# A change to a kernel

A Trainium2 kernel in raw Bass. Each change is traced through the code before it is run; then its result is given, and at the end why.

## The inputs

From the reference program:

~~~python
D_MODEL = 1024
BATCH = 1
SEQ = 512
DEPTH = 1
N_META = 16
EPS = 1e-6
ATT_HEADS = 8
ATT_HEAD_DIM = 64
ATT_WIDTH = ATT_HEADS * ATT_HEAD_DIM
Q_BLOCK = 128
HGRN_HEADS = 8
HGRN_K = 128
HGRN_V = 128
HGRN_KEY_WIDTH = HGRN_HEADS * HGRN_K
HGRN_WIDTH = HGRN_HEADS * HGRN_V
HGRN_CHUNK = 64
N_GROUPS = 4
EXPERTS_PER_GROUP = 8
N_EXPERTS = N_GROUPS * EXPERTS_PER_GROUP
TOP_K = 2
EXPERT_FF = 512
MOE_BLOCK = 128
IN_SIZES = (ATT_WIDTH, ATT_WIDTH, ATT_WIDTH, ATT_HEADS, HGRN_KEY_WIDTH, HGRN_KEY_WIDTH, HGRN_WIDTH, HGRN_WIDTH, D_MODEL, D_MODEL)
IN_WIDTH = sum(IN_SIZES)
D_FF = 2816
FOURIER_GROUPS = 8
FOURIER_GROUP_DIM = 64
D_FOURIER = FOURIER_GROUPS * FOURIER_GROUP_DIM
D_SCONV = 512
SCONV_WIDTH = 3
DN_HEADS = 4
DN_HEAD_DIM = 128
D_DN = DN_HEADS * DN_HEAD_DIM
DN_CONV_WIDTH = 3
CHUNK = 64
N_BRANCH = 3
PROJ_SIZES = (D_FOURIER, 3 * D_SCONV, 3 * D_DN, D_DN, 2 * DN_HEADS, 2 * DN_HEADS, N_BRANCH * D_MODEL)
_drawn_inputs = setup_inputs
def setup_inputs(seed=0):
    out = dict(first_inputs(seed))
    for name, value in second_inputs(seed + 1).items():
        if name != "x":
            out[name + "_2"] = value
    return out
def setup_inputs(seed=0):
    import zlib
    import numpy as np
    out = dict(_drawn_inputs(seed))
    spreads = {}
    factors = {'hgrn_norm_w': 3.416, 'b_router_group': 6.093, 'b_router_expert': 4.662, 'dn_norm_2': 3.91}
    for name, (base, spread) in spreads.items():
        noise = np.random.default_rng([zlib.crc32(name.encode()), seed]).standard_normal(out[name].shape)
        drawn = base * np.exp(spread * noise) if base else spread * noise
        out[name] = jnp.asarray(drawn.astype(out[name].dtype))
    for name, factor in factors.items():
        out[name] = (out[name] * factor).astype(out[name].dtype)
    return out
~~~

## The kernel

This version passes the check below. Parts that the changes do not touch are left out, as marked.

~~~python
from contextlib import ExitStack
import numpy as np
import concourse.bass as bass
from concourse import mybir
F32 = mybir.dt.float32
F32R = mybir.dt.float32r
I32 = mybir.dt.int32
U32 = mybir.dt.uint32
ALU = mybir.AluOpType
ACT = mybir.ActivationFunctionType
AX = mybir.AxisListType.X
MUL, ADD, SUB, MAX = ALU.mult, ALU.add, ALU.subtract, ALU.max
D, NM, S, L = 1024, 16, 512, 528
HF = 264
FF, NE, EFF = 2816, 32, 512
# ... lines 16 to 22 stand in the diff
SLOT = 2048
NSLOT = 4
BIG = 1e30
SETS = {"log": "natural_log_exp_and_others", "exp": "exp_and_others", "sigmoid": "sigmoid_and_others",
        "silu": "silu_and_others"}
HOLDS = {ACT.Ln: ("log",), ACT.Exp: ("log", "exp"), ACT.Tanh: ("exp", "sigmoid", "silu"), ACT.Sigmoid: ("sigmoid",),
         ACT.Silu: ("silu",)}
VECW = {"mix": 8, "lb": 16, "hn": 1, "ffn": 8, "fin": 8, "g": 48, "sc": 12, "dc": 36, "dn": 1, "fb": 1, "al": 8,
        "dt": 8, "rb": 36}
CONW = {"id": 128, "u": 128, "ui": 128, "li": 128, "tri": 128, "mf": 128, "mb": 128, "lv": 7 * 64, "rst": L, "io": 64,
        "tok": 4}
def offsets(widths):
    at, n = {}, 0
    for name, w in widths.items():
        at[name] = n
        n += w
    return at, n
VEC, NVEC = offsets(VECW)
CON, NCON = offsets(CONW)
def constants():
# ... lines 43 to 82 left out
    return {"con": c, "lv2": np.ascontiguousarray(lv2[:, :, :, :C2]).reshape(128, -1), "dft": full.reshape(len(FOLD), 128, 2 * LF), "dfs": small}
# ... lines 84 to 92 left out
    def at(self, n):
        return self.sem, self.base + n
    def last(self):
        return self.sem, self.base + self.n
class Signals:
    def __init__(self, nc):
        self.nc, self.idle, self.open, self.count = nc, {}, [], 0
    def take(self, engine, name):
        idle = self.idle.setdefault(engine, [])
        if idle:
            sem, base = idle.pop(0)
# ... lines 104 to 107 left out
        self.open.append(s)
# ... lines 109 to 117 left out
    def dma(self, name):
        return self.take("dma", name)
    def pdma(self, name):
        return self.take("pdma", name)
    def close(self, kept=()):
        for s in self.open:
            if s not in kept:
                self.idle[s.engine].append((s.sem, s.base + s.n))
        self.open = list(kept)
class K:
    def __init__(self, nc, a, out):
        self.nc, self.a, self.out = nc, a, out
        self.P, self.V, self.A, self.G, self.SP = nc.tensor, nc.vector, nc.scalar, nc.gpsimd, nc.sync
        self.sig = Signals(nc)
        self.ps = nc.alloc_psum_tensor("ps", [128, 8, 512], F32).ap()
        self.until = [()] * 8
        self.set = None
# ... lines 135 to 141 stand in the diff
        self.con = {n: con[:, CON[n]:CON[n] + w] for n, w in CONW.items()}
        self.vec = {n: vec[:, VEC[n]:VEC[n] + w] for n, w in VECW.items()}
        self.ident = self.con["id"]
        self.wf, self.wr = sb("wf", [128, 8, 8]), sb("wr", [128, 8, 36])
        self.hT = sb("hT", [128, 8, L])
        self.uT, self.ul = self.both("uT", [128, 8, L])
        self.sq, self.rb = sb("sq", [128, 2, L]), sb("rb", [128, L])
        self.fin, self.eps2 = sb("fing", [128, 2, 8]), sb("eps2", [128, 1])
        self.ones, self.eps, self.warm = sb("o1", [128, 128]), sb("eps", [128, 1]), sb("warm", [128, 1])
        self.vrow = nc.dram_tensor("vrow", [S, D], F32, kind="Internal").ap()
    def sb(self, name, shape, dt=F32):
        return self.nc.alloc_sbuf_tensor(name, shape, dt).ap()
    def both(self, name, shape, st=None):
        at = -(-self.nc.sbuf_base // 32) * 32
        x = st.enter_context(self.nc.sbuf_tensor(name, shape, F32)).ap() if st else self.sb(name, shape)
        return x, self.nc.alloc_sbuf_tensor_at(name + "r", shape, F32R, offset=at).ap()
    def at(self, name, shape, offset, dt=F32):
        return self.nc.alloc_sbuf_tensor_at(name, shape, dt, offset=offset).ap()
    def high(self, st, name):
        self.uh = st.enter_context(self.nc.sbuf_tensor(name, [128, 8, L], F32R)).ap()
# ... lines 162 to 170 left out
    def wide(self, b, p=128):
        return self.ps[0:p, b:b + 2, 0:HF]
    def take(self, *banks):
        for value in dict.fromkeys(v for b in banks for v in self.until[b]):
            self.P.wait_ge(*value)
# ... lines 176 to 189 left out
    def lend(self, more, rounded, *free, last=False):
        for i in range(more.shape[1]):
            self.slots.append((more[:, i, :], rounded[:, i, :]))
            sem, n = self.idle_landed.pop(0) if self.idle_landed else (
                self.nc.alloc_semaphore(f"weights{len(self.landed)}"), 0)
            self.landed.append(sem)
            self.landings.append(n)
            self.reuse.append(free)
            self.order.insert(len(self.order) if last else i, len(self.slots) - 1)
    def early(self, more, rounded, src, *free):
        for value in free:
            self.SP.wait_ge(*value)
        sem, n = self.idle_landed.pop(0) if self.idle_landed else (
            self.nc.alloc_semaphore(f"early{len(self.sent_early)}"), 0)
        self.SP.dma_start(more, src).then_inc(sem, 16)
        self.sent_early.append(((more, rounded), sem, n + 16))
    def adopt(self, *readers_done):
        place = self.sent_early.pop(0)
        self.places.append(place)
        self.loads += 1
        self.slots.append(place[0])
        self.landed.append(place[1])
        self.landings.append(place[2])
        self.reuse.append(readers_done)
        self.order.append(len(self.slots) - 1)
    def take_back(self, n):
        first = len(self.slots) - n
        self.order = [s for s in self.order if s < first]
        self.idle_landed += [(self.landed[s], self.landings[s]) for s in range(first, first + n)]
    def load(self, src, n, *readers_done):
        s = self.order.pop(0)
        self.order.append(s)
        for value in self.reuse[s]:
            self.SP.wait_ge(*value)
        self.SP.dma_start(self.slots[s][0][:, 0:n], src).then_inc(self.landed[s], 16)
        self.reuse[s] = readers_done
# ... lines 226 to 231 stand in the diff
        return self.places[i][0][1]
    def there(self, i):
        return self.places[i][1:]
    def join(self, *sigs):
        for eng in (self.P, self.V, self.A, self.G):
            for s in sigs:
                eng.wait_ge(*s.last())
def after(eng, *values):
    for sem, n in values:
        eng.wait_ge(sem, n)
def split(r0, r1):
    return [(r0, r1)] if r1 - r0 <= 512 else [(0, HF), (HF, L)]
def two(x):
    return x.rearrange("p (a c) -> p a c", a=2)
def kt(w, n=8):
    return w.rearrange("p (t c) -> p t c", t=n)
def linear(k, b, w, x, r0, r1, first=None):
    for t in range(len(w)):
        if first:
            k.P.wait_ge(*first.at(t + 1))
# ... lines 252 to 254 left out
def linear3(k, b, w, xh, xl, r0, r1, first=None, at=0):
    wh, wl = w
    n = len(wh)
    for t in range(n):
        if first:
            k.P.wait_ge(*first.at(at + t + 1))
# ... lines 261 to 265 left out
def beside3(k, parts, banks, ws, xh, xl, r0, r1, t):
    ins = []
    k.P.wait_ge(*parts.high.at(t + 1))
    for b, (wh, wl) in zip(banks, ws):
# ... lines 270 to 273 left out
    for b, (wh, wl) in zip(banks, ws):
        for j, (c0, c1) in enumerate(split(r0, r1)):
            i = k.mm(k.ps[:, b + j, 0:c1 - c0], wh[t], xl[t][:, c0:c1], False, t == 7)
        ins.append(i)
# ... lines 278 to 295 left out
class Norm:
# ... lines 297 to 330 left out
    def gathered_pe(self, before=0, behind=0):
# ... lines 332 to 341 left out
    def root_act(self, *values, sums=None):
        k, n = self.k, self.n
        src = k.wide(6) if n > 512 else k.ps[:, 6, 0:n]
# ... lines 345 to 348 left out
        k.A.activation(two(rb) if n > 512 else rb, src, ACT.Ln, bias=k.eps[:, 0:1], scale=1.0 / D).then_inc(
# ... lines 350 to 365 left out
class Entry:
    def __init__(self, k, r0, gains, y, hi, lo, ahead):
        self.k, self.r0, self.n, self.gains, self.W = k, r0, L - r0, gains, ahead
# ... lines 369 to 403 left out
    def root_act(self):
# ... lines 405 to 408 left out
        k.A.activation(two(rb) if n > 512 else rb, k.wide(6) if n > 512 else k.ps[:, 7, 0:n], ACT.Ln, bias=k.eps[:, 0:1],
# ... lines 410 to 412 left out
class Split:
    def __init__(self, k, name):
        self.k, self.place, self.size, self.before = k, [], [], {}
        self.cast, self.rest, self.used = k.sig.act("cast" + name), k.sig.dve("rest" + name), k.sig.pe("used" + name)
        self.sigs = [self.cast, self.rest, self.used]
    def load(self, src):
        k, n = self.k, src.shape[-1]
        self.place.append(k.loads)
        self.size.append(n)
        k.load(src, n, self.used.at(len(self.place)))
        return len(self.place) - 1
    def part(self, i):
        return self.k.chunk(self.place[i])[:, 0:self.size[i]]
    def halves(self, i):
        w, n = self.k.rounded(self.place[i]), self.size[i]
# ... lines 428 to 437 left out
    def ahead_act(self, i, d=2):
        j = self.cast.n
        while j <= min(i + d, len(self.place) - 1) and self.place[j] - len(self.k.order) < self.place[i]:
            self.cast_act(j)
            j += 1
        self.before[i] = j
# ... lines 444 to 452 left out
class Parts:
    def __init__(self, k, name):
        self.k, self.high, self.low = k, k.sig.act("high" + name), k.sig.dve("low" + name)
    def high_act(self, src, h, *values, scale=1.0):
        after(self.k.A, *values)
        (self.k.A.copy(h, src) if scale == 1.0 else self.k.A.mul(h, src, scale)).then_inc(self.high.next(), 1)
    def low_dve(self, src, h, l, i, *values, scale=1.0):
# ... lines 460 to 462 left out
        (V.tensor_tensor(l, src, h, SUB) if scale == 1.0 else V.scalar_tensor_tensor(
            out=l, in0=src, scalar=scale, in1=h, op0=MUL, op1=SUB)).then_inc(self.low.next(), 1)
def setup(k):
# ... lines 466 to 471 left out
    for m in range(4):
        k.SP.dma_start(k.hT[:, 2 * m:2 * m + 2, :], a["hT"][:, 2 * m:2 * m + 2, :]).then_inc(k.ld_h[m].landing(), 16)
# ... lines 474 to 505 left out
class Attention:
    TODO = [(p, j, q) for p in range(4) for j in range(2) for q in range(4)]
    def __init__(self, k, st, norm, parts, oaT):
        self.ahead = None
# ... lines 510 to 518 left out
        self.score, self.turned, self.value = sig.pe("score"), sig.pe("turned"), sig.pe("value")
# ... lines 520 to 525 left out
        self.sigs = [self.value, self.o_out, self.turn_dve]
        self.W = Split(k, "a")
        k.lend(*k.both("amore", [128, 3, SLOT], st))
        self.bank = {}
    def sp(self):
        k = self.k
        for p in range(4):
            for x in range(3):
                self.W.load(k.a["w_att"][p, :, 1024 * x:1024 * x + 1024])
# ... lines 535 to 603 left out
    def value_pe(self, n):
# ... lines 605 to 615 left out
        ins.then_inc(self.value.next(), 1)
        if n % 8 == 7:
            k.give((6,), self.o_out.at(p + 1))
    def act(self):
# ... lines 620 to 630 left out
        for n in range(len(self.TODO) + 2):
            if n < len(self.TODO):
                if n % 8 == 3 and n < 24:
                    self.project_act(n // 8 + 1)
                if n in (25, 27, 29):
                    self.ahead.cast_act((n - 25) // 2)
# ... lines 637 to 646 left out
            if n >= 2 and (n - 2) % 8 == 7:
                p = (n - 2) // 8
                A.wait_ge(*self.value.at(n - 1))
# ... lines 650 to 652 left out
    def project_act(self, p):
# ... lines 654 to 664 left out
        A.copy(two(self.vd), k.wide(self.bank["v", p])).then_inc(self.vd_out.next(), 1)
# ... lines 666 to 669 left out
    def dve(self):
# ... lines 671 to 675 left out
        V.tensor_scalar(two(f0), k.wide(self.bank["forget"], 8), k.vec["fb"][0:8, 0:1], None, ADD).then_inc(g.next(), 1)
# ... lines 677 to 687 left out
        for n in range(len(self.TODO) + 1):
            if n < len(self.TODO):
                if n % 8 == 3 and n < 24:
                    self.project_dve(n // 8 + 1)
                if n in (26, 28, 30):
                    self.ahead.rest_dve((n - 26) // 2)
                u, q, nk = n % 3, n % 4, NM + 128 * (n % 4 + 1)
                V.wait_ge(*self.score.at(n + 1))
                if n >= 3:
                    V.wait_ge(*self.value.at(n - 2))
# ... lines 698 to 710 left out
    def project_dve(self, p):
# ... lines 712 to 715 left out
        for j in range(2):
            ins = V.tensor_copy(two(self.ka[0:64, i, j, :]), k.wide(self.bank["k", p])[64 * j:64 * j + 64])
        ins.then_inc(self.k_out.next(), 1)
    def pool(self):
        k, G = self.k, self.k.G
        G.wait_ge(*self.gate_dve.at(5))
        for p in range(4):
            if p >= 2:
                G.wait_ge(*self.value.at(8 * (p - 1)))
            G.dma_start(self.ka[64:65, p % 2], self.fx[2 * p:2 * p + 2, 2, :]).then_inc(self.c_row[p % 2].landing(), 16)
class Branch:
# ... lines 727 to 733 left out
    def load(self, W, m):
        k = self.k
        self.W = W
        self.part[m] = W.load(k.a["w_oa"][m, :, 0:1024])
        self.chunk[m] = k.loads
        k.load(k.a["w_oa"][m, :, 1024:1536], 512, self.prod.at(m + 1))
# ... lines 740 to 782 left out
class Fill:
    def __init__(self):
        self.rest = []
    def __call__(self, n):
        while n and self.rest:
            if next(self.rest[0], None) is None:
                self.rest.pop(0)
            n -= 1
def load_head(k, W, part, h):
    for n in "fqvg":
        x = "qfvg".index(n)
        part[n, h] = W.load(k.a["w_hg"][h, :, 1024 * x:1024 * x + 1024])
class Hgrn:
    def __init__(self, k, st, oh, branch, W, part, ahead):
        self.k, self.oh, self.branch, self.ahead = k, oh, branch, ahead
# ... lines 798 to 833 left out
    def sp(self):
        k = self.k
        for h in range(10):
            if 0 < h < 8:
                load_head(k, self.W, self.part, h)
            for m in BESIDE[h]:
                self.branch.load(self.W, m)
# ... lines 841 to 934 left out
    def act(self):
# ... lines 936 to 941 left out
        for h in range(10):
            fill.rest += ([self.project_act(h)] if h < 8 else []) + [self.branch.act(m) for m in BESIDE[h]]
            for n in range(8 if h else 0):
                if h == 9 and n in (4, 5):
                    self.ahead.cast_act(n - 4)
# ... lines 947 to 965 left out
    def project_act(self, h):
        k, A, i, i3 = self.k, self.k.A, h % 2, h % 3
        yield from self.product_act("f", h)
        A.activation(two(self.fs), k.wide(self.bank["f", h]), ACT.Sigmoid).then_inc(self.f_sig.next(), 1)
# ... lines 970 to 983 left out
        A.copy(two(self.vd), k.wide(self.bank["v", h])).then_inc(self.vd_out.next(), 1)
# ... lines 985 to 1028 left out
    def dve(self):
# ... lines 1030 to 1047 left out
        for h in range(10):
            fill.rest += ([self.project_dve(h)] if h < 8 else []) + [self.branch.dve(m) for m in BESIDE[h]]
            for n in range(8 if h else 0):
                if h == 9 and n in (4, 5):
                    self.ahead.rest_dve(n - 4)
# ... lines 1053 to 1086 left out
    def level_dve(self, h, n):
# ... lines 1088 to 1133 left out
        src = k.ps[:, self.bank["level", h, n], 0:256].rearrange("p (c n x) -> p c n x", c=4, n=nb)
        mask = k.con["lv"][:, 64 * n:64 * n + 64].rearrange("p (n x) -> p n x", n=nb).bitcast(I32)
        for c in range(4):
            ins = V.copy_predicated(dst[:, c], mask, src[:, c])
# ... lines 1138 to 1160 left out
class MixOut:
# ... lines 1162 to 1172 left out
    def product_pe(self, i, xh, xl, r0, first, free):
# ... lines 1174 to 1176 left out
        linear3(k, b, w, tiles(xh, 8), tiles(xl, 8), r0, r0 + S, first).then_inc(self.W.used.next(), 1)
# ... lines 1178 to 1265 left out
def block1(k):
    loads = [k.ld_vec, k.ld_con, k.ld_wf, k.ld_wr]
    with ExitStack() as st:
        k.high(st, "buh")
        oaT = st.enter_context(k.nc.sbuf_tensor("oaT", [128, 4, S], F32)).ap()
        with ExitStack() as st2:
            first = FirstNorm(k)
            att = Attention(k, st2, first.n, first.parts, oaT)
# ... lines 1274 to 1276 left out
            att.ahead = W
            first.act(att.W)
            first.pe()
            first.dve(att.forget, att.W)
            att.pe()
            att.act()
            att.dve()
            att.pool()
            k.join(*att.sigs, *k.ld_h, k.ld_con)
            k.sig.close(loads + W.sigs)
        oh_at = k.nc.sbuf_base
        oh = st.enter_context(k.nc.sbuf_tensor("oh", [128, 8, S], F32)).ap()
        with ExitStack() as st2:
            branch = Branch(k, st, oaT)
            W2 = Split(k, "m1")
            rec = Hgrn(k, st2, oh, branch, W, part, W2)
            k.spill1 = k.nc.dram_tensor("hspill1", [128, 8, L], F32, kind="Internal").ap()
            k.spilled = k.sig.pdma("spilled")
# ... lines 1295 to 1308 stand in the diff
            rec.dve()
            k.join(*rec.sigs, k.spilled)
            k.sig.close(loads + W2.sigs)
        norm = Norm(k, NM, True)
        mix = MixOut(k, st, oh, oh_at, branch.gt, norm, W2)
        mix.pe()
        mix.act()
        mix.dve()
        mix.pool()
        k.join(*mix.sigs)
        k.sig.close(loads + norm.sigs + [mix.gained, mix.logits, mix.lg_out])
    return mix, [s.last() for s in mix.sigs]
class Route:
    def __init__(self, k, st, mix, nxt):
        self.k, self.mix, self.norm, self.nxt = k, mix, mix.nrm, nxt
        sb = lambda name, shape, dt=F32: st.enter_context(k.nc.sbuf_tensor(name, shape, dt)).ap()
        self.lg, self.oh = sb("lg", [128, 4, 36]), sb("roh", [128, 2, 4, 32])
        self.ee, self.e2, self.pre = sb("ree", [128, 4, 32]), sb("re2", [128, 4, 32]), sb("rpre", [128, 4, 32])
# ... lines 1327 to 1346 left out
        self.biased, self.gdiff, self.vdiff, self.both = (sig.dve(n) for n in ("biased", "gdiff", "vdiff", "both"))
# ... lines 1348 to 1354 left out
    def pe(self):
# ... lines 1356 to 1371 left out
        P.wait_ge(*self.both.at(1))
        self.bank["rank"] = b = k.pair()
        flat = lambda x: x.rearrange("p a e -> p (a e)")
        k.mm(k.ps[:, b, 0:128], k.con["u"], flat(self.e2), True, False)
        P.wait_ge(*self.summed.at(4))
        k.mm(k.ps[:, b, 32:128], k.ones, flat(self.pre[:, 0:3, :]), False, True)
# ... lines 1378 to 1454 left out
    def choose_dve(self):
# ... lines 1456 to 1504 left out
        V.tensor_tensor(e2, oh[:, 0], oh[:, 1], ADD).then_inc(self.both.next(), 1)
        V.wait_ge(*self.both.at(1))
# ... lines 1507 to 1575 left out
        over = k.ps[0:64, b + 1, NBLK:NBLK + NOV]
        V.tensor_scalar(self.more, over, -1.0, float(S), MUL, ADD).then_inc(self.given.next(), 1)
        V.tensor_scalar(self.tokens, over, -1.0, float(S), MUL, ADD).then_inc(self.given.next(), 1)
        V.tensor_copy(self.gates, k.ps[:, b + 1, 0:NBLK]).then_inc(self.given.next(), 1)
        self.nxt.meta_dve()
        V.tensor_tensor(self.cmp, end[0:1].unsqueeze(1).to_broadcast([1, NOV, 32]),
                        iota[0:1, 0:NOV].unsqueeze(2).to_broadcast([1, NOV, 32]), ALU.is_le).then_inc(s.next(), 1)
        V.wait_ge(*s.last())
        V.tensor_reduce(self.ovf, self.cmp, AX, ADD).then_inc(s.next(), 1)
        V.wait_ge(*s.last())
        V.tensor_scalar(self.ov[:, 1:1 + NOV], self.ovf, NE - 1.0, None, ALU.min).then_inc(self.blocks.next(), 1)
        V.tensor_copy(self.ov[:, 0:1], end[0:1, 31:32]).then_inc(self.blocks.next(), 1)
class Experts:
    def __init__(self, k, st, route, more, free, nxt, ahead):
        self.nxt, self.ahead = nxt, ahead
        self.k, self.route, self.xg, self.idx = k, route, route.xg, route.idx
        sb = lambda name, shape, dt=F32: st.enter_context(k.nc.sbuf_tensor(name, shape, dt)).ap()
        self.more = more
# ... lines 1594 to 1599 stand in the diff
        part = lambda x, j: x[:, 1024 * j:1024 * j + 1024]
        self.yb, self.yl, self.yh = [part(y, j) for j in (0, 1)], [part(r, j) for j in (0, 1)], [part(r, j) for j in (2, 3)]
        self.chunk0 = k.loads
        sig = k.sig
        self.got = [sig.pdma(f"got{i}") for i in range(2)]
        self.xturn, self.hturn, self.into, self.outof = sig.pe("xturn"), sig.pe("hturn"), sig.pe("into"), sig.pe("outof")
        self.comb = sig.pe("ecomb")
        self.x_out, self.silu, self.y_act, self.high = sig.act("exout"), sig.act("silu"), sig.act("ey"), sig.act("eyhigh")
        self.prod, self.h_out, self.y_dve, self.low = sig.dve("eprod"), sig.dve("ehout"), sig.dve("ey"), sig.dve("eylow")
        self.ones, self.added, self.split = sig.dve("eones"), sig.dve("eadded"), sig.dve("esplit")
        self.sigs = [self.added, self.outof, self.silu]
    def chunk_in(self, e):
        return self.chunk0 + (6 * e - 2 if e else 0)
    def chunk_out(self, e):
        return self.chunk0 + (6 * e + 8 if e < NE - 1 else 6 * e + 4)
    def bank(self, what, e):
        if what == "to" and e >= 4 * NE - 8:
            return 6 + e % 2
        if what == "to" and e >= 4 * NE - 8:
            return 6 + e % 2
        if what == "to":
            return (1, 3, 5, 7)[e % 4]
        if what == "in" and e == 1:
            return 3
        return {"x": 0, "in": 2, "h": 4, "out": 6}[what]
    def steps(self, e):
        return range(4 * (e - 3), 4 * (e - 3) + 4) if e >= 3 else ()
    def sp(self):
# ... lines 1628 to 1643 stand in the diff
        for e in range(NE + 1):
            if e < NE:
                self.product_pe("in", e, self.xT[:, e % 2], self.chunk_in(e), 4, self.x_out.at(e + 1), self.into,
                                self.prod.at(e + 1))
                if e == 0:
                    self.nxt.meta_pe()
            if e + 1 < NE:
                self.rows_pe(e + 1)
            if e:
                self.turn_pe(e - 1)
                for n in self.steps(e):
                    self.to_pe(n)
                self.product_pe("out", e - 1, self.hT[:, (e - 1) % 2], self.chunk_out(e - 1), 2, self.h_out.at(e),
                                self.outof, self.y_act.at(e), self.y_dve.at(e))
    def to_pe(self, n):
        k, b, (q, m) = self.k, self.bank("to", n), divmod(n, 8)
        k.take(b)
        if m == 0:
# ... lines 1662 to 1699 left out
    def act(self):
        k, A = self.k, self.k.A
        self.rows_act(0)
        for e in range(NE + 1):
# ... lines 1704 to 1707 left out
            if e < NE:
                k.table(ACT.Silu)
                A.wait_ge(*self.into.at(4 * e + 4))
# ... lines 1711 to 1714 left out
            if e == NE:
                self.ahead.cast_act(0)
            if e:
                q, p = (e - 1) // 2, 64 * ((e - 1) % 2)
                A.wait_ge(*self.outof.at(2 * e))
# ... lines 1720 to 1730 left out
        self.ahead.cast_act(1)
        self.ahead.cast_act(2)
    def rows_act(self, e):
        k, A = self.k, self.k.A
        A.wait_ge(*self.xturn.at(e + 1))
        if e >= 2:
            A.wait_ge(*self.into.at(4 * (e - 1)))
        A.copy(self.xT[:, e % 2].rearrange("p a c -> p (a c)"), k.ps[:, self.bank("x", e), :]).then_inc(
            self.x_out.next(), 1)
    def dve(self):
        k, V = self.k, self.k.V
        gates, pair = self.route.gates, self.route.pair
        for e in range(NE + 1):
            if e:
                V.wait_ge(*self.hturn.at(e))
                if e >= 3:
                    V.wait_ge(*self.outof.at(2 * (e - 2)))
# ... lines 1748 to 1762 left out
            elif e:
                q, p = (e - 1) // 2, 64 * ((e - 1) % 2)
                V.wait_ge(*self.outof.at(2 * e))
# ... lines 1766 to 1781 left out
    def second_rest_dve(self):
# ... lines 1783 to 1785 left out
        V.wait_ge(*self.outof.at(2 * NE))
# ... lines 1787 to 1796 left out
        k.V.tensor_tensor(h, h, k.ps[:, self.bank("to", n), :], ADD).then_inc(self.added.next(), 1)
# ... lines 1798 to 1807 left out
    def gather_pool(self, q):
        k = self.k
        k.G.indirect_dma_start(out=self.xg[:, q % 2, :], out_offset=None, in_=k.vrow,
                               in_offset=bass.IndirectOffsetOnAxis(ap=self.idx[:, q:q + 1], axis=0),
                               bounds_check=S - 1, oob_is_err=False).then_inc(self.got[q % 2].landing(), 16)
class Overflow:
    def __init__(self, k, st, route):
        self.k, self.route, self.idx, self.ov = k, route, route.more, route.ov
        sb = lambda name, shape, dt=F32: st.enter_context(k.nc.sbuf_tensor(name, shape, dt)).ap()
        self.wo, self.ix, self.xg = sb("ovw", [128, 4, SLOT]), sb("ovi", [64, 1], U32), sb("ovx", [64, D])
        self.xT, self.hb = sb("ovxT", [128, 8, 64]), sb("ovh", [64, 2, 512])
        self.hT, self.yb = sb("ovhT", [128, 4, 64]), sb("ovy", [64, D])
        self.tk, self.gt, self.to = sb("ovt", [64, 1]), sb("ovg", [64, 1]), sb("ovto", [64, S])
        sem = lambda n: Sig(k.nc.alloc_semaphore("over_" + n), 0, n)
        self.turned, self.into, self.outof = sem("turned"), sem("into"), sem("outof")
# ... lines 1823 to 1825 left out
    def run(self, count, *before):
        k, nc = self.k, self.k.nc
        with nc.If(count > 0):
            k.join(*before)
            for s in before:
                k.SP.wait_ge(*s.last())
            with nc.Fori(0, NOV) as j:
                with nc.If(j < count):
                    e = k.SP.value_load(self.ov[0:1, bass.ds(j + 1, 1)], min_val=0, max_val=NE - 1)
                    self.sp(e)
                    self.dve(j)
                    self.pool()
                    self.pe()
                    self.act()
                    nc.all_engine_barrier()
                    n = self.got.sem.num
                    nc.gpsimd.dma_reset(range(n, n + 1))
                    nc.gpsimd.sem_clear(self.got.sem)
                    for s in (self.turned, self.into, self.outof, self.picked, self.moved, self.gated, self.summed,
                              self.silu, self.spread, *self.there):
                        nc.sync.sem_clear(s.sem)
                    nc.all_engine_barrier()
# ... lines 1848 to 1858 stand in the diff
        G.wait_ge(*self.picked.at(2))
        G.indirect_dma_start(out=self.xg, out_offset=None, in_=k.vrow,
                             in_offset=bass.IndirectOffsetOnAxis(ap=self.ix, axis=0), bounds_check=S - 1,
                             oob_is_err=False).then_inc(self.got.landing(), 16)
    def pe(self):
        k, P = self.k, self.k.P
        P.wait_ge(*self.got.at(16))
        for x in range(8):
            ins = k.tr(k.ps[:, 0, 64 * x:64 * x + 64], self.xg[:, 128 * x:128 * x + 128])
        ins.then_inc(self.turned.next(), 1)
        P.wait_ge(*self.moved.at(1))
        for c in range(4):
            P.wait_ge(*self.there[c].at(16))
            for t in (2 * c, 2 * c + 1):
                for h in range(2):
                    o = 1024 * (t % 2) + 512 * h
                    ins = k.mm(k.ps[0:64, 1 + h, :], self.xT[:, t, :], self.wo[:, c, o:o + 512], t == 0, t == 7)
            ins.then_inc(self.into.next(), 1)
# ... lines 1877 to 1881 left out
        for c in range(2):
            P.wait_ge(*self.there[4 + c].at(16))
            for t in (2 * c, 2 * c + 1):
                for h in range(2):
                    o = 1024 * (t % 2) + 512 * h
                    ins = k.mm(k.ps[0:64, 4 + h, :], self.hT[:, t, :], self.wo[:, c, o:o + 512], t == 0, t == 3)
            ins.then_inc(self.outof.next(), 1)
# ... lines 1889 to 1892 left out
    def act(self):
        k, A = self.k, self.k.A
        A.wait_ge(*self.into.at(4))
        A.activation(self.hb[:, 0, :], k.ps[0:64, 1, :], ACT.Silu).then_inc(self.silu.next(), 1)
    def dve(self, j):
        k, V = self.k, self.k.V
        V.memset(self.xg, 0.0).then_inc(self.picked.next(), 1)
        V.tensor_copy(self.ix, self.idx[:, bass.ds(j, 1)]).then_inc(self.picked.next(), 1)
        V.tensor_copy(self.tk, self.route.tokens[:, bass.ds(j, 1)]).then_inc(self.picked.next(), 1)
        V.tensor_copy(self.gt, self.route.gates[0:64, bass.ds(j + NE, 1)]).then_inc(self.picked.next(), 1)
# ... lines 1903 to 1911 left out
        V.wait_ge(*self.outof.at(2))
# ... lines 1913 to 2064 left out
def experts(k, mix, free, kept):
    W = Split(k, "f1")
    end = BlockEnd(k)
    with ExitStack() as st:
# ... lines 2069 to 2074 left out
        with ExitStack() as st2:
# ... lines 2076 to 2080 left out
            for eng in (k.P, k.V, k.A, k.G, k.SP):
# ... lines 2082 to 2096 left out
def first_parts(k, W, w):
    for i in range(4):
        W.load(k.a[w][i // 2, :, 1024 * (i % 2):1024 * (i % 2) + 1024])
class Ffn:
    NT = [8, 8, 6]
    def __init__(self, k, st, name, r0, norm, W, w_fi, w_fo, g1, nxt, free):
# ... lines 2103 to 2110 left out
        k.lend(*k.both("fmore" + name, [128, 3, SLOT], st), *free)
# ... lines 2112 to 2126 left out
    def acc(self, b):
        return self.k.wide(b) if self.r0 == 0 else self.k.ps[:, b, 0:L - self.r0]
    def row(self, x):
        return two(x) if self.r0 == 0 else x
    def sp(self):
        k, W = self.k, self.W
        for g in range(3):
            for j in range(self.NT[g]):
                for x in range(2):
                    if self.place(g, j) + x >= len(W.place):
                        W.load(k.a[self.w_fi][8 * g + j, :, 1024 * x:1024 * x + 1024])
            n = 128 * self.NT[g]
            for c in range(4):
                for x in range(2):
                    W.load(k.a[self.w_fo][g, c, :, n * x:n * x + n])
        k.take_back(3)
    def give(self, b, value):
        self.k.give((b, b + 1) if self.r0 == 0 else (b,), value)
# ... lines 2145 to 2182 left out
    def pe(self):
# ... lines 2184 to 2187 left out
        for g in range(3):
            nt = self.NT[g]
            for j in range(nt):
                for x in range(2):
                    i = self.place(g, j) + x
                    if i < 4:
                        continue
# ... lines 2195 to 2252 left out
    def dve(self):
        k, r0, V, W, y, nxt = self.k, self.r0, self.k.V, self.W, self.k.uT, self.nxt
        rb = self.row(k.rb[:, 0:L - r0])
        for g in range(3):
# ... lines 2257 to 2274 left out
            for m in range(8):
# ... lines 2276 to 2279 left out
                if not nxt and g == 2 and m >= 4:
                    continue
                V.wait_ge(*W.used.at(i + 1))
                dst, src = self.row(y[:, m, r0:L]), self.acc(self.bank[i])
                if g == 0:
                    V.tensor_copy(dst, src).then_inc(self.y.next(), 1)
                else:
                    V.wait_ge(*self.y.at(8 * g - 7 + m))
                    V.tensor_tensor(dst, src, dst, ADD).then_inc(self.y.next(), 1)
# ... lines 2289 to 2313 left out
class Tail:
    POOLED = ((0, 1, 2, 3, 4, 5, 6), (4, 5, 6, 7))
    SENT = (((0, 2), (2, 4), (4, 6), (6, 8)), ((4, 6), (6, 8), (0, 2), (2, 4)))
    def __init__(self, f, st):
        self.f, self.k, self.post = f, f.k, f.post
        k, sig = f.k, f.k.sig
        self.first, self.root = sig.pe("tfirst"), sig.act("troot")
# ... lines 2321 to 2324 left out
        self.gain = st.enter_context(k.nc.sbuf_tensor("tgain", [128, 8], F32)).ap()
        self.order = ((0, 1, 2, 3, 4, 5, 6, 7), (4, 5, 6, 7, 0, 1, 2, 3))
# ... lines 2327 to 2334 left out
    def scaled_at(self, x, m):
        return self.scaled.at(8 * x + self.order[x].index(m) + 1)
    def added_at(self, x, m):
        if m in self.POOLED[x]:
            return self.pooled.at(len(self.POOLED[0]) * x + self.POOLED[x].index(m) + 1)
        return self.added.at((8 - len(self.POOLED[0])) * x + [n for n in range(8) if n not in self.POOLED[x]].index(m) + 1)
    def product_pe(self, x, m):
# ... lines 2342 to 2350 left out
        ins.then_inc((f.W.used if x else self.first).next(), 1)
# ... lines 2352 to 2387 left out
    def y_dve(self, x, m):
        k, V, f, c = self.k, self.k.V, self.f, self.cols(x)
        V.wait_ge(*(f.W.used.at(f.out(2, m) + 1) if x else self.first.at(m - 3)))
# ... lines 2391 to 2404 left out
    def add(self, eng, done, x, m):
        h, y = self.k.hT[:, m, self.cols(x)], self.k.uT[:, m, self.cols(x)]
        eng.wait_ge(*self.scaled_at(x, m))
        eng.tensor_tensor(h, h, y, ADD).then_inc(done.next(), 1)
    def dve(self):
# ... lines 2410 to 2431 left out
        for m in self.order[1]:
# ... lines 2433 to 2439 left out
    def sp(self):
        k, SP = self.k, self.k.SP
        for x in range(2):
            for n, (a, b) in enumerate(self.SENT[x]):
                for m in range(a, b):
                    SP.wait_ge(*self.added_at(x, m))
                SP.dma_start(k.out[:, a:b, self.half(x)], k.hT[:, a:b, self.cols(x)]).then_inc(
# ... lines 2447 to 2451 left out
def ffn(k, name, r0, norm, W, g1, nxt, kept, free, ahead=None):
    with ExitStack() as st:
        f = Ffn(k, st, name, r0, norm, W, "w_fi" + name, "w_fo" + name, g1, nxt, free)
        f.sp()
        if ahead:
            ahead()
# ... lines 2458 to 2475 left out
class Decays:
# ... lines 2477 to 2505 left out
    def src(self):
        return self.k.ps[0:C2, self.bank["logit"], 0:96].rearrange("p (n c) -> p n c", n=NC2)
    def act1(self, W, i):
# ... lines 2509 to 2511 left out
        A.activation(self.be, self.src()[:, :, 0:8], ACT.Sigmoid).then_inc(self.beta.next(), 1)
# ... lines 2513 to 2520 left out
    def row_dve(self, W, i):
        k, V = self.k, self.k.V
        V.wait_ge(*W.used.at(i + 1))
        V.tensor_tensor(two(self.bl), k.wide(self.bank["row"], 16), two(k.rb[0:16, :]), MUL).then_inc(self.row_out.next(), 1)
    def dve1(self):
# ... lines 2526 to 2528 left out
        V.tensor_tensor(x, self.src()[:, :, 8:16], k.vec["dt"][0:C2].unsqueeze(1).to_broadcast([C2, NC2, 8]),
# ... lines 2530 to 2564 left out
class ConvFourier:
    def __init__(self, k, st, norm, gains, sc, fo, dec):
# ... lines 2567 to 2585 left out
        order = [(j, x) for j in range(4) for x in (3, 0, 1, 2)]
        self.part = {c: n + (n > 3) for n, c in enumerate(order)}
        self.ba = 4
    @staticmethod
    def load(k, W):
        for j in range(4):
            for x in (3, 0, 1, 2):
                W.load(k.a["w_sf"][j, :, 1024 * x:1024 * x + 1024])
            if j == 0:
                W.load(k.a["w_ba"])
# ... lines 2596 to 2653 left out
    def act(self):
        k, A = self.k, self.k.A
        W = self.W
        for j in range(4):
# ... lines 2658 to 2662 left out
            A.copy(two(self.uf[:, i, 0:L]), k.wide(self.bank[j, 3])).then_inc(self.f_out.next(), 1)
# ... lines 2664 to 2667 left out
            A.copy(two(self.bt[:, i]), k.wide(self.bank[j, 0])).then_inc(self.b_out.next(), 1)
            W.ahead_act(part[1])
            A.wait_ge(*W.used.at(part[1] + 1))
            A.copy(two(self.ct[:, i]), k.wide(self.bank[j, 1])).then_inc(self.c_out.next(), 1)
# ... lines 2672 to 2689 left out
    def dve(self):
# ... lines 2691 to 2695 left out
        for j in range(4):
# ... lines 2697 to 2719 left out
            V.tensor_tensor(two(x), k.wide(self.bank[j, 2]), two(self.ct[:, i]), MUL).then_inc(self.x_raw.next(), 1)
# ... lines 2721 to 2764 left out
class Gates:
# ... lines 2766 to 2773 left out
    def load(self, W, m):
        k, w = self.k, self.k.a["w_out2"][m]
        self.W = W
        self.part["f", m] = W.load(w[:, 0:1024])
        self.part["s", m] = W.load(w[:, 1024:2048])
        self.chunk[m] = k.loads
        k.load(w[:, 3072:4096], 1024, self.prod.at(2 * m + 2))
        self.part["d", m] = W.load(w[:, 2048:3072])
# ... lines 2782 to 2873 left out
class DeltaNet:
# ... lines 2875 to 2915 left out
    def load(self, n, h):
        x = "qkvz".index(n)
        self.weights[n, h] = self.W.load(self.k.a["w_dn"][h, :, 1024 * x:1024 * x + 1024])
    def sp(self):
        for n in "kqv":
            self.load(n, 0)
        for h in range(4):
            self.load("z", h)
            self.gates.load(self.W, 2 * h)
            for n in "kqv" if h < 3 else "":
                self.load(n, h + 1)
            self.gates.load(self.W, 2 * h + 1)
# ... lines 2928 to 2943 left out
    def stream(self, h, z, gates, project):
        a = [z(h), gates(2 * h)]
        if h < 3:
            a.append(project(h + 1))
        return a + [gates(2 * h + 1)]
    def source(self, n, h):
        return self.q2[:, h % 2, :] if n == "q" else self.kv1[:, "kv".index(n), :]
    def part(self, b, n, p=128):
        return self.k.ps[0:p, b + n // 3, C2 * (n % 3):C2 * (n % 3) + C2]
    def at(self, x, d, n):
        return x[:, d, C2 * n:C2 * n + C2]
    def row(self, b):
        return self.k.ps[0:C2, b:b + 2, 0:HF]
    def order(self, step, d):
# ... lines 2958 to 2962 left out
    def pe(self):
# ... lines 2964 to 2966 left out
        fill.rest.append(self.project_pe(0))
# ... lines 2968 to 3110 left out
    def step_pe(self, h, step, d, fill):
        k, P = self.k, self.k.P
        n = self.order(step, d)
# ... lines 3114 to 3150 left out
    def act(self):
# ... lines 3152 to 3154 left out
        fill.rest.append(self.project_act(0))
# ... lines 3156 to 3183 left out
    def row_act(self, n, h, x):
        k, A = self.k, self.k.A
        A.wait_ge(*self.W.used.at(self.weights[n, h] + 1))
        A.copy(two(self.xb[:, x, 1:L + 1]), k.wide(self.bank[n, h])).then_inc(self.x_out.next(), 1)
# ... lines 3188 to 3195 left out
    def root_act(self, h, x):
# ... lines 3197 to 3201 left out
        A.activation(two(k.rb), k.wide(self.bank["norm", h, x]), ACT.Ln, bias=k.eps[:, 0:1]).then_inc(self.log.next(), 1)
# ... lines 3203 to 3254 left out
    def decay_act(self, h, fill):
        k, A = self.k, self.k.A
        k.table(ACT.Exp)
        for d in range(2):
            A.wait_ge(*self.sums.at(2 * h + d + 1))
            A.activation(two(self.EG[:, d, :]), k.wide(self.bank["sums", h, d]), ACT.Exp).then_inc(
# ... lines 3261 to 3284 left out
    def solve_act(self, h, d):
# ... lines 3286 to 3291 left out
        A.copy(two(self.wT[:, d, :]), k.wide(self.bank["w", h, d])).then_inc(self.w_out.next(), 1)
    def step_act(self, h, step, d, fill):
        k, A = self.k, self.k.A
        n = self.order(step, d)
# ... lines 3296 to 3314 left out
    def dve(self):
# ... lines 3316 to 3318 left out
        fill.rest.append(self.project_dve(0))
# ... lines 3320 to 3341 left out
    def conv_dve(self, n, h, pos, *free):
        k, V = self.k, self.k.V
        j = "qkv".index(n)
# ... lines 3345 to 3437 left out
    def step_dve(self, h, step, d, fill):
        k, V = self.k, self.k.V
        n = self.order(step, d)
# ... lines 3441 to 3493 left out
class MixerEnd:
    def __init__(self, k, st, dn, gates, net, gains, nxt):
# ... lines 3496 to 3501 left out
        self.chunk0 = k.loads
# ... lines 3503 to 3508 left out
    def sp(self):
        k = self.k
        for j in range(2):
            k.load(k.a["w_d2"][j], 2048, self.prod.at(4 * j + 4))
        for c in range(4):
            for x in range(2):
                self.W.load(k.a["w_o2"][c, :, 1024 * x:1024 * x + 1024])
# ... lines 3516 to 3658 left out
def ktiles(w):
    return w.reshape(w.shape[0] // 128, 128, w.shape[1]).transpose(1, 0, 2)
def side(*parts):
    a = np.concatenate(parts, axis=2)
    return a.reshape(128, -1)
def layout(i):
# ... lines 3665 to 3667 left out
    o["hT"] = np.concatenate([i["meta_tokens"], i["x"][0]], 0).T.reshape(8, 128, L).transpose(1, 0, 2)
    o["m2T"] = i["meta_tokens_2"].T.reshape(8, 128, NM).transpose(1, 0, 2)
    col = lambda v: v.reshape(-1, 128).T
# ... lines 3671 to 3680 left out
    put("dc", np.concatenate([col(i["dn_conv_w_2"][0, j]) for j in range(3)], 1))
    put("dn", col(i["dn_norm_2"][0]))
    put("fb", i["attn_forget_b"][0][:, None])
    put("al", np.broadcast_to(i["dn_A_log_2"][0].reshape(1, 8), (128, 8)))
    put("dt", np.broadcast_to(i["dn_dt_bias_2"][0].reshape(1, 8), (128, 8)))
    put("rb", np.broadcast_to(np.concatenate([i["b_router_group"][0], i["b_router_expert"][0]])[None], (128, 36)))
    o["vec"] = vec
    w = ktiles(i["w_in"][0])
    s = np.cumsum([0, 512, 512, 512, 8, 1024, 1024, 1024, 1024, 1024, 1024])
    at = lambda j, t: w[:, :, s[j] + 128 * t:s[j] + 128 * t + 128]
    o["w_att"] = np.stack([np.concatenate([side(at(x, p)) for x in range(3)], 1) for p in range(4)])
    o["w_f"] = w[:, :, s[3]:s[4]]
    o["w_hg"] = np.stack([np.concatenate([side(at(4 + x, h)) for x in range(4)], 1) for h in range(8)])
    wa, wh = ktiles(i["w_attn_out"][0]), ktiles(i["w_hgrn_out"][0])
    t = lambda x, m: x[:, :, 128 * m:128 * m + 128]
    o["w_oa"] = np.stack([np.concatenate([side(at(8, m)), side(t(wa, m))], 1) for m in range(8)])
    o["w_oh"] = np.stack([np.concatenate([side(at(9, m)), side(t(wh, m))], 1) for m in range(8)])
    two = lambda x: np.stack([np.concatenate([side(t(x, 2 * c)), side(t(x, 2 * c + 1))], 1) for c in range(4)])
# ... lines 3699 to 3707 stand in the diff
        wo = ktiles(i[f"ffn{n}_wo_2"][0])
        f = np.zeros((3, 4, 128, 2048), np.float32)
        for g in range(3):
            for c in range(4):
                x = np.concatenate([side(t(wo[:, 8 * g:8 * g + 8], 2 * c + m)) for m in range(2)], 1)
                f[g, c, :, :x.shape[1]] = x
        o["w_fo" + n] = f
    w = ktiles(i["w_in_2"][0])
    s2 = {"f": 0, "b": 512, "c": 1024, "h": 1536, "q": 2048, "k": 2560, "v": 3072, "z": 3584,
          "gf": 4112, "gs": 5136, "gd": 6160}
    at = lambda j, m: w[:, :, s2[j] + 128 * m:s2[j] + 128 * m + 128]
    o["w_ba"] = side(np.concatenate([w[:, :, 4096:4112], np.zeros((128, 8, 112), np.float32)], 2))
    o["w_sf"] = np.stack([np.concatenate([side(at(x, j)) for x in "bchf"], 1)
                          for j in range(4)])
    o["w_dn"] = np.stack([np.concatenate([side(at(x, j)) for x in "qkvz"], 1)
                          for j in range(4)])
    f, c, d = (ktiles(i[n][0]) for n in ("w_fourier_2", "w_sconv_out_2", "w_dn_out_2"))
# ... lines 3725 to 3730 left out
def program(nc, a, out):
# ... lines 3732 to 3735 left out
    with ExitStack() as k.st:
# ... lines 3737 to 3740 left out
        ffn(k, "1", 0, norm, W, 1, mixed, kept, free, lambda: ConvFourier.load(k, conv))
        second = lambda: Entry(k, NM, gain(k, 4), k.at("mgb", [128, 8, L], 147424), k.uh,
                               k.at("ful2", [128, 8, L], 116928, F32R), Split(k, "f2"))
        last, free = mixer(k, mixed, second, kept)
        f = ffn(k, "2", NM, last, last.W, 5, None, kept, free)
    for s in f.sent:
        k.SP.wait_ge(*s.last())
def kernel(**inputs):
# ... lines 3749 to 3758 left out
    return np.ascontiguousarray(y.transpose(1, 0, 2).reshape(D, S).T)[None]
~~~

## The check

Each version is built for the chip and then run in the instruction-level simulator with its race detector on. The run must end, and the outputs must be finite and agree with the reference within bounds. A version can fail by a data race, a semaphore race, a deadlock, NaN or inf, wrong values, a read of memory that it has not written, or a refusal by the build. The simulator fills memory that was never written with NaN and refuses most reads of bytes that still belong to an earlier tile.

## Change 1, to the kernel above

~~~diff
--- before.py
+++ after.py
@@ -16,7 +16,7 @@
 CAP = 64
 NOV = 16
 NBLK = NE + NOV
-EARLY = 5
+EARLY = 4
 C2, NC2 = 88, 6
 LF, FOLD = L // 2 + 1, ((0, 88), (88, 176), (176, 265))
 EPS = 1e-6
@@ -135,7 +135,9 @@
         self.turn = 0
         self.slots, self.landed, self.landings, self.reuse, self.order = [], [], [], [], []
         self.places, self.loads, self.idle_landed, self.sent_early = [], 0, [], []
-        self.lend(*self.both("ring", [128, NSLOT, SLOT]))
+        ring = self.both("ring", [128, NSLOT, SLOT])
+        self.ring = ring[0]
+        self.lend(*ring)
         sb = self.sb
         con, vec = sb("con", [128, NCON]), sb("vec", [128, NVEC])
         self.con_all, self.vec_all = con, vec
@@ -226,6 +228,18 @@
         self.landings[s] += 16
         self.places.append((self.slots[s], self.landed[s], self.landings[s]))
         self.loads += 1
+    def load_two(self, wide, src, *readers_done):
+        first, second = self.order.pop(0), self.order.pop(0)
+        self.order += [first, second]
+        for s in (first, second):
+            for value in self.reuse[s]:
+                self.SP.wait_ge(*value)
+        self.SP.dma_start(wide, src).then_inc(self.landed[first], 16)
+        self.landings[first] += 16
+        for s, done in zip((first, second), readers_done):
+            self.reuse[s] = (done,)
+            self.places.append((self.slots[s], self.landed[first], self.landings[first]))
+            self.loads += 1
     def chunk(self, i):
         return self.places[i][0][0]
     def rounded(self, i):
@@ -1295,14 +1309,15 @@
             k.G.dma_start(k.spill1, k.hT).then_inc(k.spilled.landing(), 16)
             rec.pool()
             rec.sp()
-            ahead, rounded = k.at("eahead", [128, EARLY, SLOT], 182464), k.at("eaheadr", [128, EARLY, SLOT], 182464, F32R)
+            ahead, rounded = k.at("eahead", [128, EARLY, SLOT], 190656), k.at("eaheadr", [128, EARLY, SLOT], 190656, F32R)
+            k.ahead = ahead
             for w, n in (("w_oh", 8), ("w_o", 4)):
                 for m in range(n):
                     for x in range(2):
                         W2.load(k.a[w][m, :, 1024 * x:1024 * x + 1024])
                     i = m - 3
                     if w == "w_oh" and 0 <= i < EARLY:
-                        k.early(ahead[:, i, :], rounded[:, i, :], k.a["w_ein"][i // 4, i % 4],
+                        k.early(ahead[:, i, :], rounded[:, i, :], k.a["w_ein"][0, i // 2, :, SLOT * (i % 2):SLOT * (i % 2) + SLOT],
                                 W2.used.at(1))
             rec.pe()
             rec.act()
@@ -1594,6 +1609,12 @@
         both = k.both("rmore", [128, more, SLOT], st)
         k.lend(*(x[:, 0:1, :] for x in both), route.rturn.at(4))
         k.lend(*(x[:, 1:more - EARLY, :] for x in both), *free)
+        n = len(k.slots)
+        k.order = [*range(n - 6, n), *((0, 1, 2, 3) if k.order.index(0) < k.order.index(2) else (2, 3, 0, 1))]
+        flat = lambda x: x.rearrange("p a c -> p (a c)")
+        self.wide = {n - 6 + 2 * i: flat(both[0][:, 1 + 2 * i:3 + 2 * i, :]) for i in range(3)}
+        self.wide |= {n + 2 * i: flat(k.ahead[:, 2 * i:2 * i + 2, :]) for i in range(2)}
+        self.wide |= {2 * i: flat(k.ring[:, 2 * i:2 * i + 2, :]) for i in range(2)}
         self.xT, self.hT, self.ac = route.xT, route.hT, route.ac
         self.to = sb("eto", [128, 2, S], F32R)
         y, r = (x.rearrange("p a c -> p (a c)") for x in (k.uT, k.ul))
@@ -1628,16 +1649,19 @@
         k = self.k
         for i in range(EARLY):
             k.adopt(self.into.at(i + 1))
-        for e in range(NE + 1):
+        for e in range(1, NE + 1):
             if e < NE:
-                for c in range(4):
-                    if 4 * e + c < EARLY:
-                        continue
-                    k.load(k.a["w_ein"][e, c], 2048, self.into.at(4 * e + c + 1))
-            if e:
-                for c in range(2):
-                    k.load(k.a["w_eout"][e - 1, c], 2048, self.outof.at(2 * (e - 1) + c + 1))
+                for c in (0, 2):
+                    self.load(k.a["w_ein"][e, c // 2], (e, c) == (3, 0), self.into, 4 * e + c + 1)
+            self.load(k.a["w_eout"][e - 1], e in (2, NE), self.outof, 2 * (e - 1) + 1)
         k.take_back(self.more)
+    def load(self, src, apart, used, n):
+        k = self.k
+        if apart:
+            for c in range(2):
+                k.load(src[:, SLOT * c:SLOT * c + SLOT], SLOT, used.at(n + c))
+        else:
+            k.load_two(self.wide[k.order[0]], src, used.at(n), used.at(n + 1))
     def pe(self):
         self.k.busy(6, 11)
         self.rows_pe(0)
@@ -1848,11 +1872,13 @@
     def sp(self, e):
         k, SP = self.k, self.k.SP
         for c in range(4):
-            SP.dma_start(self.wo[:, c, :], k.a["w_ein"][bass.ds(e, 1), c].rearrange("a p m -> (a p) m")).then_inc(
+            SP.dma_start(self.wo[:, c, :], k.a["w_ein"][bass.ds(e, 1), c // 2, :, SLOT * (c % 2):SLOT * (c % 2) + SLOT].rearrange(
+                "a p m -> (a p) m")).then_inc(
                 self.there[c].landing(), 16)
         for c in range(2):
             SP.wait_ge(*self.into.at(c + 1))
-            SP.dma_start(self.wo[:, c, :], k.a["w_eout"][bass.ds(e, 1), c].rearrange("a p m -> (a p) m")).then_inc(
+            SP.dma_start(self.wo[:, c, :], k.a["w_eout"][bass.ds(e, 1), :, SLOT * c:SLOT * c + SLOT].rearrange(
+                "a p m -> (a p) m")).then_inc(
                 self.there[4 + c].landing(), 16)
     def pool(self):
         k, G = self.k, self.k.G
@@ -3699,9 +3725,9 @@
     o["w_o"] = two(ktiles(i["w_o"][0]))
     o["w_r"] = np.concatenate([ktiles(i["w_router_group"][0]), ktiles(i["w_router_expert"][0])], 2)
     e = i["w_expert_in"][0]
-    o["w_ein"] = e.reshape(NE, 4, 2, 128, 1024).transpose(0, 1, 3, 2, 4).reshape(NE, 4, 128, 2048)
+    o["w_ein"] = e.reshape(NE, 2, 4, 128, 1024).transpose(0, 1, 3, 2, 4).reshape(NE, 2, 128, 4096)
     e = i["w_expert_out"][0]
-    o["w_eout"] = e.reshape(NE, 2, 2, 128, 1024).transpose(0, 1, 3, 2, 4).reshape(NE, 2, 128, 2048)
+    o["w_eout"] = e.reshape(NE, 4, 128, 1024).transpose(0, 2, 1, 3).reshape(NE, 128, 4096)
     for n in "12":
         wi = ktiles(i[f"ffn{n}_wi_2"][0])
         o["w_fi" + n] = np.stack([np.concatenate([side(t(wi, j)), side(t(wi, 22 + j))], 1) for j in range(22)])
~~~

### Trace

1. Hunks in order.
- a. `EARLY` goes from 5 to 4.
- b. `k.ring` keeps the F32 view of ring slots 0 to 3.
- c. New `load_two`: pops two slots, waits on both `reuse` values, and issues one DMA into `wide` on `landed[first]`; both places record that semaphore.
- d. `eahead` moves from 182464 to 190656 with 4 slots; the early source is re-indexed.
- e. `Experts.__init__` reorders `k.order` and builds `self.wide`.
- f. `Experts.sp` starts at e=1 and loads pairs; `apart` cases load singly.
- g. `Overflow.sp` sources are re-indexed.
- h. Layouts of `w_ein` and `w_eout` change.

2. Layout (h, d, g). Old chunk c of `w_ein` held k-tiles 2c and 2c+1. New `w_ein[e, j]` holds k-tiles 4j to 4j+3 in 4096 columns. Chunk c = `[e, c//2, :, 2048*(c%2):+2048]` gives tiles 4(c//2)+2(c%2) and the next: c=1 gives 2,3 and c=3 gives 6,7, equal to 2c, 2c+1. `w_eout[e]` holds tiles 0 to 3; columns `SLOT*c` give 2c, 2c+1. Early load i=3 reads `[0, 1, :, 2048:4096]`, tiles 6,7. The overflow slices have shape [1,128,2048] before `(a p) m`, with the dynamic index still on dim 0. Contents match.

3. Space (d). Old end: 182464 + 5·8192 = 223424. New: 190656 + 4·8192 = 223424. The region is a subset of the old one. The early wait `W2.used.at(1)` is unchanged, and m=3..6 send i=0..3.

4. Slot numbering (e). `take_back` filters `k.order` and does not shorten `k.slots`, so numbers only grow. The first `lend` adds `both[:,0]` as slot X. The second adds `both[:,1:more-EARLY]`. The value of `more` is left out. `wide` assumes slots n−6..n−1 are `both[:,1..6]`, which needs `more - EARLY` = 7, so more = 11. Cross-check with `take_back(self.more)`: lent slots plus adopted slots = 1 + (more−EARLY−1) + EARLY = more, for either `EARLY`. With more = 11: X = n−7, six slots n−6..n−1, adopted n..n+3, and `first = n+4−11 = n−7`. The count is self-consistent, but more = 11 itself is not printed.

5. What does the new order drop? It holds n−6..n−1 and the four ring slots; X is no longer in it. Does X lose a needed use? `both[:,0]` is lent behind `route.rturn.at(4)`, and without a load it is never read through `places`. Other lent slots: `amore` is lent in Attention, and its `take_back` is not printed; any such remnant is also dropped, which only reduces reuse. `k.order.index(0)` and `index(2)` exist since ring slots are always kept.

6. Pair order. Call A,B,C = (n−6,n−5),(n−4,n−3),(n−2,n−1); D,E the ring pairs; `adopt` appends F=(n,n+1), G=(n+2,n+3). Order has 14 slots, 7 pairs, each led by a key of `wide`. Single loads come two at a time in `apart`, each popping and appending one slot, so pairing survives. Does `k.order[0]` stay a key? Every step rotates by 2, starting at n−6, so it is always a pair head: n−6, n−4, n−2, 2, 0, n, n+2. The second popped slot is the adjacent one, matching the wide view.

7. Place indices against `chunk_in`/`chunk_out`. `chunk0 = k.loads` is taken in `__init__`; this assumes no load lies between it and `sp`, and the change adds none. Places 0–3 adopted (in 0). e=1: in 1 at 4–7 (`6·1−2` = 4), out 0 at 8–9 (`6·0+8` = 8). e=2: in 2 at 10–13, out 1 at 14–15 (14). e=31: in at 184–187, out 30 at 188–189 (188). e=32: out 31 at 190–191 = `6·31+4`. All agree; each `load_two` adds two places.

8. Reuse waits. Pair loads in issue order: p0 in1a→A, p1 in1b→B, p2 out0→C, p3 in2a→D, p4 in2b→E, p5 out1→F (apart), p6 in3a→G (apart), p7 in3b→A. A waits `free` first, then `into.at(5)`, `into.at(6)` recorded from `used.at(n), used.at(n+1)` with n = 4·1+0+1 = 5. Chunks c=0,1 of expert 1 finish at `into` 5 and 6, as the old `4*e+c+1`. For out: n = 2(e−1)+1, matching old `2*(e-1)+c+1`. D and E wait on W2's last `used` values stored in `reuse`. F waits `into.at(1)`, `(2)` from `adopt`. Each write follows its slots' readers.

9. Deadlock? Load p waits on the readers of p−7. PE order: in e, then out e−1, the same as load order. p7 (in3b) waits on in1 chunks, consumed long before. Middle: in16a is p45, waits on p38 = out12 (e=13's third load), consumed before in14. Readers always precede in PE order, so no cycle arises. The `to_pe` steps do not wait on later loads in the printed lines.

10. Semaphore counts. Each load on `landed[first]` waits for the readers of the previous load on both slots; those readers waited on the previous landing. So only one DMA is in flight per semaphore; with two in flight, by the Trainium skill, DMA: Bandwidth & Descriptors, a wait on a multiple of 16 can pass before the first has fully landed. Is the issue ordered after the earlier landing even where the semaphore differs? For F and G the second slot's earlier data landed on its own `early` semaphore; the `apart` loads use each slot's own semaphore first, then pair loads use the first's, after `outof.at(3)`/`(4)`, whose matmuls followed both landings. Ring pair D: the first slot's semaphore had its W2 landing waited on before `used`. The second slot's `landings` stays unchanged and matches its real value.

11. Last load: p index for e=32 is 3·31 = 93; 93 mod 7 = 2, pair C, apart. Slot n−1 gets a single load on its own semaphore, taken in `lend` from `idle_landed` or fresh, with `landings` the stored base. It waits on p86's readers (out 28, `outof.at(57)`, `(58)`). The value waited on is base+16. Closed by `self.landings[s] += 16`.

12. After `take_back`. Order keeps ring slots only, in pair order. The last ring pair loads are p87 (D) and p88 (E), in 30; `first_parts` single loads into slot 1 or 3 wait on that slot's `reuse`, and use its own semaphore with a correct count. Returned idle semaphores carry true counts, including unused X. A returned semaphore reused by a later `lend` or `early` starts after all its landings only through the waits in left-out lines; the last increments on them are waited on by PE as before.

13. Readers use the F32R `rounded` alias per slot, the writer the flattened F32 view at the same bytes: `both[0][:,1:3,:]` is contiguous per partition, 16 KiB, shape [128,4096] as the source. The consumer waits through `there(i)`, now `landed[first]`, in left-out lines. The DMA from SP is a plain F32 copy, legal.

14. Weighing. No printed line yields a fault. The riskiest new access is the wide write over two slots; it is closed by the double `self.SP.wait_ge(*value)` loop in `load_two` and by both places recording `landed[first]`. The alignment of `wide` rests on `more` = 11, consistent with step 4 but unprinted. The forecast is a pass.

Verdict before the run: it passes the check (chance of passing: 80 in 100).

### Result

The version passed the check.

## Why change 1 passed

A near version read memory that it had not written, or went out of bounds:

~~~text
RuntimeError: Attempt to read data for sbuf tensor eahead_1976 (id: 56) accessed memory that's potentially conflicting with
  - rmore (line 158, 
~~~

From that version to this one:

~~~diff
--- before.py
+++ after.py
@@ -1311,4 +1311,5 @@
             rec.sp()
             ahead, rounded = k.at("eahead", [128, EARLY, SLOT], 190656), k.at("eaheadr", [128, EARLY, SLOT], 190656, F32R)
+            k.ahead = ahead
             for w, n in (("w_oh", 8), ("w_o", 4)):
                 for m in range(n):
@@ -1613,5 +1614,5 @@
         flat = lambda x: x.rearrange("p a c -> p (a c)")
         self.wide = {n - 6 + 2 * i: flat(both[0][:, 1 + 2 * i:3 + 2 * i, :]) for i in range(3)}
-        self.wide |= {n + 2 * i: flat(both[0][:, 7 + 2 * i:9 + 2 * i, :]) for i in range(2)}
+        self.wide |= {n + 2 * i: flat(k.ahead[:, 2 * i:2 * i + 2, :]) for i in range(2)}
         self.wide |= {2 * i: flat(k.ring[:, 2 * i:2 * i + 2, :]) for i in range(2)}
         self.xT, self.hT, self.ac = route.xT, route.hT, route.ac
~~~

The exposed place is the wide write over the four adopted slots. `adopt` stores them as `(more, rounded)` taken from `eahead` and `eaheadr` at 190656, slots n to n+3. `load_two` writes into `wide` but records `self.slots[s]`, so readers go through the slot's own views. The wide view must therefore cover the same bytes under the slot's own tensor.

`k.ahead = ahead` and `flat(k.ahead[:, 2 * i:2 * i + 2, :])` give this: the pair load writes `eahead` itself.

The near version wrote these pairs through `both[0][:, 7 + 2 * i:9 + 2 * i, :]`, rows 7 to 10 of `rmore`. The message names a read of `eahead` conflicting with `rmore`, so the two tensors overlap, likely in those rows. After such a write the bytes were last written under `rmore`, while the slot is still read as `eahead`, and the simulator refused the read. The message and the check's refusal of bytes that belong to an earlier tile fit this rule, which the check holds most reads to: bytes read under one tensor must not have been last written under another that overlaps it. The first such write is pair load p12 (expert 5, c=0, slots n and n+1), since p5 and p6 are `apart` and write `self.slots[s][0]`. The reading instruction is not named.

If those rows are exactly the `eahead` bytes, the chip would likely read the right data; not run.

The trace in hindsight. Steps 6, 8 and 10 decided it: pairing survives, and each wide write follows both slots' readers. Step 13 checked only the `rmore` view and did not test the `k.ahead` view, the one the near version broke.

Step 9 is right: "in16a is p45, waits on p38 = out12 (e=13's third load), consumed before in14" has right indices, and `pe` runs in 13, out 12, in 14, so it holds. Step 11 is right: p93 waits on p86, out 28. Step 13 is false in "Readers use the F32R `rounded` alias per slot": the refused read is of `eahead`, the F32 view, while the F32R view is named `eaheadr`. Step 10 gives `outof.at(3)`/`(4)` for both F and G, but only F waits on those; G, after the single loads of in3a, waits on `into.at(13)` and `into.at(14)`. Neither slip changes the verdict.

Step 4 rested on the unprinted `more`; the pass supports 11, as does the near version's row 10. Steps 12 and 13 rested on left-out waits.

To carry over. When two slot loads merge into one wide DMA, check that each wide view is cut from the same tensor that the slots' readers use, above all for slots adopted from a tensor placed at a fixed offset over another allocation.
